# A change to a kernel

A Trainium2 kernel in Tile for eight cores. Each change is traced through the code before it is run; then its result is given, and at the end why.

## The inputs

From the reference program:

~~~python
D_MODEL = 1024
BATCH = 1
SEQ = 512
DEPTH = 2
DEC_BATCH = 1
DEC_SEQ = 256
PAST_LEN = 128
N_META = 16
BLOCK = 128
WINDOW = 128
N_HEADS = 8
N_KV_HEADS = 2
GQA_GROUP = N_HEADS // N_KV_HEADS
HEAD_DIM = 64
Q_DIM = N_HEADS * HEAD_DIM
KV_DIM = N_KV_HEADS * HEAD_DIM
POOL_DIM = D_MODEL // 2
POOL_WINDOWS = (2, 4, 8, 16)
N_POOL_GROUPS = len(POOL_WINDOWS)
POOL_GROUP = POOL_DIM // N_POOL_GROUPS
IN_DIM = Q_DIM + 2 * KV_DIM + POOL_DIM
MIX_DIM = Q_DIM + POOL_DIM
N_FOURIER_GROUPS = 4
FOURIER_GROUP = D_MODEL // N_FOURIER_GROUPS
D_FF = 2816
N_EVEN = (DEPTH + 1) // 2
N_ODD = DEPTH // 2
EPS = 1e-6
NEG_INF = -1e30
kernel_name = "hybrid_bidir_swa_pool_fnet_encoder"
_drawn_inputs = setup_float32
def setup_float32(seed: int = 0) -> dict:
    key = jax.random.key(0)
    ks = jax.random.split(key, 20)
    f32 = jnp.float32
    def nrm(k, shape, scale):
        return jax.random.normal(k, shape, f32) * scale
    def gain(k, shape):
        return 1.0 + 0.02 * jax.random.normal(k, shape, f32)
    return {
        "x_prompt": nrm(ks[0], (BATCH, SEQ, D_MODEL), 1.0),
        "x_sample": nrm(ks[1], (DEC_BATCH, DEC_SEQ, D_MODEL), 1.0),
        "meta_tokens": nrm(ks[2], (N_META, D_MODEL), 1.0),
        "norm_ffn1": gain(ks[3], (DEPTH, D_MODEL)),
        "ffn1_w_gate": nrm(ks[4], (DEPTH, D_MODEL, D_FF), D_MODEL ** -0.5),
        "ffn1_w_up": nrm(ks[5], (DEPTH, D_MODEL, D_FF), D_MODEL ** -0.5),
        "ffn1_w_down": nrm(ks[6], (DEPTH, D_FF, D_MODEL), D_FF ** -0.5),
        "norm_mix": gain(ks[7], (DEPTH, D_MODEL)),
        "w_in_ap": nrm(ks[8], (N_EVEN, D_MODEL, IN_DIM), D_MODEL ** -0.5),
        "attn_sink": nrm(ks[9], (N_EVEN, N_HEADS), 0.5),
        "pool_w": nrm(ks[10], (N_EVEN, N_POOL_GROUPS, POOL_GROUP, POOL_GROUP), POOL_GROUP ** -0.5),
        "pool_scale": gain(ks[11], (N_EVEN, POOL_DIM)),
        "w_out_ap": nrm(ks[12], (N_EVEN, MIX_DIM, D_MODEL), MIX_DIM ** -0.5),
        "w_out_fourier": nrm(ks[13], (N_ODD, D_MODEL, D_MODEL), D_MODEL ** -0.5),
        "norm_ffn2": gain(ks[14], (DEPTH, D_MODEL)),
        "ffn2_w_gate": nrm(ks[15], (DEPTH, D_MODEL, D_FF), D_MODEL ** -0.5),
        "ffn2_w_up": nrm(ks[16], (DEPTH, D_MODEL, D_FF), D_MODEL ** -0.5),
        "ffn2_w_down": nrm(ks[17], (DEPTH, D_FF, D_MODEL), D_FF ** -0.5),
        "norm_final": gain(ks[18], (D_MODEL,)),
    }
def setup_float32(seed=0):
    import zlib
    import numpy as np
    out = dict(_drawn_inputs(seed))
    spreads = {}
    factors = {'norm_ffn1': 5.222,
     'norm_mix': 3.657,
     'attn_sink': 60.352,
     'pool_scale': 5.024,
     'norm_ffn2': 6.078,
     'norm_final': 8.391}
    for name, (base, spread) in spreads.items():
        noise = np.random.default_rng([zlib.crc32(name.encode()), seed]).standard_normal(out[name].shape)
        drawn = base * np.exp(spread * noise) if base else spread * noise
        out[name] = __import__('jax').numpy.asarray(drawn.astype(out[name].dtype))
    for name, factor in factors.items():
        out[name] = (out[name] * factor).astype(out[name].dtype)
    return out
def setup_inputs():
    return {k: jnp.asarray(v).astype(jnp.bfloat16) for k, v in setup_float32(0).items()}
~~~

## The kernel

This version passes the check below.

~~~python
import math
import ml_dtypes
import numpy as np
import concourse.bass as bass
import concourse.tile as tile
from concourse import mybir
BF = mybir.dt.bfloat16
F32 = mybir.dt.float32
I32 = mybir.dt.int32
AF = mybir.ActivationFunctionType
ALU = mybir.AluOpType
ALL = ("core_a", "core_b", "hbm")
GROUPS = [list(range(8))]
EPS = 1e-6
D = 1024
FF = 352
MT = [(0, 128), (128, 128), (256, 96)]
CH = [
    dict(name="P1", seq=0, pos=0, T=256, tiles=[(0, 128), (128, 128)]),
    dict(name="P2", seq=0, pos=256, T=272, tiles=[(0, 128), (128, 128), (256, 16)]),
    dict(name="S", seq=1, pos=0, T=272, tiles=[(0, 128), (128, 128), (256, 16)]),
]
SEQS = [528, 272]
SEQ_TILES = [[(128 * i, min(128, L - 128 * i)) for i in range((L + 127) // 128)] for L in SEQS]
def input_shard_spec():
    return {
        "ffn1_w_gate": (None, None, ALL),
        "ffn1_w_up": (None, None, ALL),
        "ffn1_w_down": (None, ALL, None),
        "ffn2_w_gate": (None, None, ALL),
        "ffn2_w_up": (None, None, ALL),
        "ffn2_w_down": (None, ALL, None),
        "norm_mix": (None, ALL),
        "norm_ffn2": (None, ALL),
        "norm_final": (ALL,),
        "attn_sink": (None, ALL),
        "w_out_ap": (None, None, ALL),
        "w_out_fourier": (None, None, ALL),
    }
def _bf(a):
    return np.ascontiguousarray(np.asarray(a, dtype=np.float64).astype(np.float32).astype(ml_dtypes.bfloat16))
def _dft(n, rows, cols, scale, fn):
    k = (np.outer(rows, cols) % n).astype(np.float64)
    return fn(2 * np.pi * k / n) * scale
def _consts():
    c = {}
    c["ident"] = _bf(np.eye(128))
    p = np.arange(128)[:, None]
    col = np.arange(384)[None, :]
    dist = np.abs(p + 128 - col)
    c["pdist"] = _bf(np.where(dist <= 128, dist.astype(np.float64), 1e36))
    c["slopes"] = np.ascontiguousarray(np.tile((2.0 ** -(np.arange(8) + 1.0))[:, None, None], (1, 128, 1)).astype(np.float32))
    fr = np.arange(256)
    cf = _dft(256, fr, fr, 1.0 / 16.0, np.cos).reshape(2, 128, 256)
    sf = _dft(256, fr, fr, 1.0 / 16.0, np.sin).reshape(2, 128, 256)
    c["dftf"] = _bf(np.stack([cf, sf]).transpose(2, 0, 1, 3))
    for s, L in enumerate(SEQS):
        nt = len(SEQ_TILES[s])
        t = np.zeros((128, nt, 2, L))
        for i, (o, n) in enumerate(SEQ_TILES[s]):
            t[:n, i, 0] = _dft(L, np.arange(o, o + n), np.arange(L), L ** -0.5, np.cos)
            t[:n, i, 1] = -_dft(L, np.arange(o, o + n), np.arange(L), L ** -0.5, np.sin)
        c["dftl%d" % s] = _bf(t)
    nt = sum(len(x) for x in SEQ_TILES)
    pb = np.zeros((8, 128, nt, 144))
    for r in range(8):
        w = (2, 4, 8, 16)[r // 2]
        j = 0
        for s, L in enumerate(SEQS):
            B = np.zeros((L, L))
            for t in range(L):
                lo, hi = max(t - w // 2, 0), min(t + w - w // 2, L)
                B[lo:hi, t] = 1.0 / (hi - lo)
                B[t, t] -= 1.0
            for o, n in SEQ_TILES[s]:
                for q in range(144):
                    t = o - 8 + q
                    if 0 <= t < L:
                        pb[r, :n, j, q] = B[o : o + n, t]
                j += 1
    c["poolb"] = _bf(pb)
    return c
def kernel(tc, ins, outs):
    nc = tc.nc
    cst = {k: nc.inline_tensor(v, name="kc_" + k) for k, v in _consts().items()}
    pools = []
    def pool(name, bufs, psum=False):
        cm = tc.psum_pool(name=name, bufs=bufs) if psum else tc.sbuf_pool(name=name, bufs=bufs)
        pools.append(cm)
        return cm.__enter__()
    P = pool("persist", 1)
    X = pool("xload", 3)
    W = pool("work", 3)
    W2 = pool("work2", 2)
    PG = pool("pg", 2, True)
    PD = pool("pd", 3, True)
    PM = pool("pm", 1, True)
    def dma(out, in_, eng=None):
        return (eng or nc.sync).dma_start(out=out, in_=in_)
    def load(name, shape, dt, src, eng=None, tag=None):
        t = P.tile(shape, dt, name=name, tag=tag, bufs=3) if tag else P.tile(shape, dt, name=name)
        dma(t[:], src, eng)
        return t
    def x_rows(ch, off, n):
        src = ins["x_prompt"] if ch["seq"] == 0 else ins["x_sample"]
        a = ch["pos"] + off
        parts = []
        if a < 16:
            parts.append((0, 16 - a, ins["meta_tokens"][a:16, :]))
            parts.append((16 - a, n - (16 - a), src[0, 0 : a + n - 16, :]))
        else:
            parts.append((0, n, src[0, a - 16 : a - 16 + n, :]))
        return parts
    xt = {}
    def load_x(ci):
        for ti, (o, n) in enumerate(CH[ci]["tiles"]):
            t = X.tile([128, D], BF, name="xt", tag="xt", bufs=8)
            for p0, pn, src in x_rows(CH[ci], o, n):
                dma(t[p0 : p0 + pn, :], src)
            xt[ci, ti] = t
    wg, wu, wd = {}, {}, {}
    def load_w(f, l, which):
        k = (f, l)
        if which == "g":
            wg[k] = load("wg%d%d" % k, [128, 8, FF], BF, ins["ffn%d_w_gate" % f][l].rearrange("(k p) f -> p k f", p=128), tag="wg")
        elif which == "u":
            wu[k] = load("wu%d%d" % k, [128, 8, FF], BF, ins["ffn%d_w_up" % f][l].rearrange("(k p) f -> p k f", p=128), tag="wu")
        else:
            t = P.tile([128, 3, D], BF, name="wd%d%d" % k, tag="wd", bufs=3)
            src = ins["ffn%d_w_down" % f][l]
            dma(t[:, 0:2, :], src[0:256, :].rearrange("(k p) f -> p k f", p=128))
            dma(t[0:96, 2, :], src[256:352, :])
            wd[k] = t
    ident = P.tile([128, 128], BF, name="ident")
    grow = P.tile([8, 128], BF, name="grow")
    growb = P.tile([9, 128], BF, name="growb")
    gcol = P.tile([128, 17], F32, name="gcol")
    grow1 = P.tile([1, 128], BF, name="grow1")
    gcol1 = P.tile([128, 1], F32, name="gcol1")
    tiny = P.tile([1, 2], F32, name="tiny")
    G_MIX, G_F2, G_FIN, G_PS = [8, 9], [10, 11], 12, 13
    load_x(2)
    dma(ident[:], cst["ident"][:, :], nc.scalar)
    dma(grow[:], ins["norm_ffn1"][0].rearrange("(k p) -> k p", p=128), nc.scalar)
    nc.vector.memset(tiny[:], 0.0)
    nc.scalar.activation(tiny[:, 1:2], tiny[:, 0:1], AF.Silu)
    load_w(1, 0, "g")
    load_w(1, 0, "u")
    load_x(1)
    load_w(1, 0, "d")
    load_x(0)
    nc.gpsimd.dma_start(out=growb[0:2, :], in_=ins["norm_mix"][:, :])
    nc.gpsimd.dma_start(out=growb[2:4, :], in_=ins["norm_ffn2"][:, :])
    nc.gpsimd.dma_start(out=growb[4:5, :], in_=ins["norm_final"][:].rearrange("(o p) -> o p", o=1))
    nc.gpsimd.dma_start(out=growb[5:9, :], in_=ins["pool_scale"][0].rearrange("(g p) -> g p", p=128))
    pid_s = nc.sync.partition_id()
    pid_p = nc.tensor.partition_id()
    zeros = P.tile([128, 512], BF, name="zeros")
    nc.vector.memset(zeros[:], 0.0)
    ones = P.tile([128, 1], BF, name="ones")
    nc.vector.memset(ones[:], 1.0)
    hb = [P.tile([128, 8, c["T"] + 4], BF, name="hb" + c["name"]) for c in CH]
    own = [P.tile([128, c["T"] + 4], BF, name="own" + c["name"]) for c in CH]
    send = [P.tile([128, 8, c["T"]], BF, name="send" + c["name"]) for c in CH]
    recv = [P.tile([128, 8, c["T"]], BF, name="recv" + c["name"]) for c in CH]
    h = [P.tile([128, c["T"]], F32, name="h" + c["name"]) for c in CH]
    rbc = [None] * 3
    rtok = [None] * 3
    bg = []
    owner = []
    vt = [P.tile([128, 3], F32, name="v" + c["name"]) for c in CH]
    def drip(n=1):
        for _ in range(min(n, len(bg))):
            bg.pop(0)()
    def flush():
        drip(len(bg))
        del owner[:]
    def merge(old):
        new = bg[:]
        del bg[:]
        while old or new:
            if old:
                bg.append(old.pop(0))
            if new:
                bg.append(new.pop(0))
    def newton(v, r):
        d = {}
        def t(k, dt=F32):
            d[k] = W2.tile([128, 3], dt, name="n" + k, tag="n" + k)
            return d[k]
        def half_step(last):
            def f1():
                y = d["y"]
                nc.vector.tensor_tensor(t("a")[:], y[:], y[:], op=ALU.mult)
            def f2():
                nc.vector.scalar_tensor_tensor(t("b")[:], in0=d["a"][:], scalar=-0.5, in1=v[:], op0=ALU.mult, op1=ALU.mult)
            def f3():
                y = d["y"]
                o = r if last else t("z")
                nc.vector.scalar_tensor_tensor(o[:], in0=d["b"][:], scalar=1.5, in1=y[:], op0=ALU.add, op1=ALU.mult)
                d["y"] = o
            return [f1, f2, f3]
        def g1():
            nc.vector.tensor_single_scalar(t("s", I32)[:], v[:].bitcast(I32), 1, op=ALU.logical_shift_right)
        def g2():
            nc.vector.tensor_scalar(t("y")[:].bitcast(I32), d["s"][:], -1.0, float(0x5F3759DF), op0=ALU.mult, op1=ALU.add)
        return [g1, g2] + half_step(False) + half_step(True)
    def finish_stats(ci):
        owner.append(ci)
        r = W.tile([128, 3], F32, name="rt", tag="rt%d" % ci, bufs=2)
        rh = W.tile([128, 3], BF, name="rh", tag="rh%d" % ci, bufs=2)
        rl = W.tile([128, 3], BF, name="rl", tag="rl%d" % ci, bufs=2)
        rtok[ci] = (r, rh, rl)
        bg.extend(newton(vt[ci], r))
        bg.append(lambda: nc.vector.tensor_copy(rh[:], r[:]))
        bg.append(lambda: nc.vector.tensor_tensor(rl[:], r[:], rh[:], op=ALU.subtract))
    def seed_stats(ci, src):
        bg.append(lambda: nc.vector.tensor_scalar(vt[ci][:], src[:], 1.0 / D, EPS, op0=ALU.mult, op1=ALU.add))
    def prep_gains():
        ps = PM.tile([128, 16], BF, name="psg0", tag="pm")
        nc.tensor.transpose(ps[:, :8], grow[:], ident[:8, :8])
        nc.vector.tensor_copy(gcol[:, :8], ps[:, :8])
    def prep_gains2():
        ps = PM.tile([128, 16], BF, name="psg1", tag="pm")
        nc.tensor.transpose(ps[:, :9], growb[:], ident[:9, :9])
        nc.vector.tensor_copy(gcol[:, 8:17], ps[:, :9])
    sst = [P.tile([128, 3], F32, name="ss" + c["name"]) for c in CH]
    for t in sst:
        nc.vector.memset(t[:], 0.0)
    def pro_square(ci, ti):
        n = CH[ci]["tiles"][ti][1]
        x = xt[ci, ti]
        junk = W2.tile([128, D], BF, name="junk", tag="junk")
        if ci == 2 and ti == 1:
            nc.vector.tensor_tensor_reduce(junk[:n, :], x[:n, :], x[:n, :], 1.0, 0.0, ALU.mult, ALU.add, sst[ci][:n, ti : ti + 1])
        else:
            nc.scalar.activation(junk[:n, :], x[:n, :], AF.Square, accum_out=sst[ci][:n, ti : ti + 1])
    def pro_stats(ci):
        seed_stats(ci, sst[ci])
        finish_stats(ci)
    def pro_transpose(ci, spare=False):
        ch = CH[ci]
        for ti, (o, n) in enumerate(ch["tiles"]):
            x = xt[ci, ti]
            if spare:
                ps = PG.tile([128, 8, 128], BF, name="pst", tag="gu"[ti % 2])
            else:
                ps = PD.tile([128, 8, 128], BF, name="pst", tag="pd")
            for k in range(8):
                nc.tensor.transpose(ps[:, k, :n], x[:n, 128 * k : 128 * k + 128], ident[:n, :n])
            if (ci, ti) != (2, 1):
                nc.vector.tensor_tensor(hb[ci][:, :, o : o + n], ps[:, :, :n], gcol[:, 0:8].unsqueeze(2).broadcast_to([128, 8, n]), op=ALU.mult)
            else:
                for k in range(8):
                    nc.scalar.activation(hb[ci][:, k, o : o + n], ps[:, k, :n], AF.Copy, scale=gcol[:, k : k + 1])
    def pro_resid(ci):
        ch = CH[ci]
        ps2 = PM.tile([128, 512], BF, name="pst2", tag="pm")
        for ti, (o, n) in enumerate(ch["tiles"]):
            nc.tensor.transpose(ps2[:, o : o + n], xt[ci, ti][:n, bass.ds(pid_p * 128, 128)], ident[:n, :n])
        nc.scalar.copy(h[ci][:], ps2[:, : ch["T"]])
    def exchange_rs(ci):
        with tc.collective(replica_groups=GROUPS, shared_outs=[recv[ci][:]], sems=1, stream="c%d" % ci) as cc:
            inc = cc.remote_dma_broadcast_einops(recv[ci][:], send[ci][:], remote_sem=cc.sems[0], rearrange="R p S f -> S p R f")
            cc.wait_inc(cc.sems[0], inc, acquire=[recv[ci][:]])
    def exchange_ag(ci):
        with tc.collective(replica_groups=GROUPS, shared_outs=[hb[ci][:]], sems=1, stream="c%d" % ci) as cc:
            inc = cc.remote_dma_broadcast_einops(hb[ci][:], own[ci][:], remote_sem=cc.sems[0], repeat="R p f -> S p R f")
            cc.wait_inc(cc.sems[0], inc, acquire=[hb[ci][:]])
    relieve = [False]
    def publish1(ci, gain):
        T = CH[ci]["T"]
        sq = W.tile([128, 272], BF, name="sq", tag="sq")
        nc.scalar.activation(sq[:, :T], h[ci][:], AF.Square)
        if relieve[0]:
            nc.scalar.activation(own[ci][:, :T], h[ci][:], AF.Copy, scale=gain)
        else:
            nc.vector.tensor_scalar(own[ci][:, :T], h[ci][:], gain, None, op0=ALU.mult)
        return sq
    def token_sums(tl, sq, dst):
        ps = PM.tile([128, 4], F32, name="pss", tag="pm")
        nt = len(tl)
        full = sum(1 for _, n in tl if n == 128)
        for i, (o, n) in enumerate(tl):
            nc.tensor.matmul(ps[:n, i : i + 1], sq[:, o : o + n], ones[:], start=True, stop=True)
        cp = nc.scalar.copy if relieve[0] else nc.vector.tensor_copy
        cp(dst[:, 0:full], ps[:, :full])
        if full < nt:
            n = tl[-1][1]
            cp(dst[:n, full:nt], ps[:n, full:nt])
    def publish2(ci, sq):
        T = CH[ci]["T"]
        token_sums(CH[ci]["tiles"], sq, own[ci][:, T : T + 4])
        exchange_ag(ci)
    def norm_stats(ci, mix=False):
        T = CH[ci]["T"]
        old = []
        if mix:
            old = bg[:]
            del bg[:]
        else:
            flush()
        sv = W.tile([128, 3], F32, name="nsv", tag="nsv%d" % ci, bufs=2)
        bg.append(lambda: nc.vector.tensor_reduce(sv[:], hb[ci][:, :, T : T + 3].rearrange("p r t -> p t r"), axis=mybir.AxisListType.X, op=ALU.add))
        seed_stats(ci, sv)
        finish_stats(ci)
        merge(old)
    def norm_bc(ci):
        ch = CH[ci]
        if ci in owner:
            flush()
        _, rh, rl = rtok[ci]
        pb = PM.tile([128, 512], F32, name="prb", tag="pm")
        for i, (o, n) in enumerate(ch["tiles"]):
            for j, t in enumerate((rh, rl)):
                nc.tensor.matmul(pb[:, o : o + n], t[:n, i : i + 1].broadcast_to([n, 128]), ident[:n, :n], start=j == 0, stop=j == 1)
        b = W.tile([128, 272], F32, name="rb", tag="rb%d" % ci, bufs=1)
        nc.scalar.copy(b[:, : ch["T"]], pb[:, : ch["T"]])
        rbc[ci] = b
    scl = [0.5] * 3
    def ffn(ci, f, l, late=False, hooks={}, dve_evac=(2, 5), tanh=False):
        scl[ci] = 0.25 if tanh else 0.5
        T = CH[ci]["T"]
        key = (f, l)
        act = W2.tile([128, 3, 272], BF, name="act", tag="act")
        pgs, pus, pds, tg = {}, {}, {}, {}
        def hook(n):
            for fn in hooks.get(n, ()):
                fn()
        def gate(mi):
            m0, mn = MT[mi]
            pgs[mi] = pg = PG.tile([128, 512], F32, name="psg", tag="g")
            for k in range(8):
                nc.tensor.matmul(pg[:mn, :T], wg[key][:, k, m0 : m0 + mn], hb[ci][:, k, :T], start=k == 0, stop=k == 7)
        def up(mi):
            m0, mn = MT[mi]
            pus[mi] = pu = PG.tile([128, 512], F32, name="psu", tag="u")
            for k in range(8):
                nc.tensor.matmul(pu[:mn, :T], wu[key][:, k, m0 : m0 + mn], hb[ci][:, k, :T], start=k == 0, stop=k == 7)
        sg = {}
        def et(mi):
            m0, mn = MT[mi]
            sg[mi] = s = W.tile([128, 272], F32, name="sg", tag="sg")
            t = W.tile([128, 272], F32, name="tg", tag="tg")
            nc.vector.tensor_tensor(t[:mn, :T], pgs[mi][:mn, :T], rbc[ci][:mn, :T], op=ALU.mult)
            drip()
            if tanh:
                tg[mi] = t
                nc.scalar.activation(s[:mn, :T], t[:mn, :T], AF.Tanh, scale=0.5)
            else:
                nc.scalar.activation(s[:mn, :T], t[:mn, :T], AF.Silu)
        def eu(mi):
            m0, mn = MT[mi]
            if tanh:
                u = W.tile([128, 272], F32, name="sg2", tag="sg2")
                nc.vector.scalar_tensor_tensor(u[:mn, :T], in0=sg[mi][:mn, :T], scalar=1.0, in1=tg[mi][:mn, :T], op0=ALU.add, op1=ALU.mult)
                drip()
                sg[mi] = u
            nc.vector.tensor_tensor(act[:mn, mi, :T], pus[mi][:mn, :T], sg[mi][:mn, :T], op=ALU.mult)
            drip()
        def down(m, k0, k1):
            if k0 == 0:
                if m < 3 or m > 4:
                    pds[m] = PD.tile([128, 512], F32, name="psd", tag="pd")
                else:
                    pds[m] = PG.tile([128, 512], F32, name="psd", tag="gu"[m - 3])
            for ki in range(k0, k1):
                kn = MT[ki][1]
                nc.tensor.matmul(pds[m][:, :T], wd[key][:kn, ki, 128 * m : 128 * m + 128], act[:kn, ki, :T], start=ki == 0, stop=ki == 2)
        def evac(m):
            if m in dve_evac:
                nc.vector.tensor_copy(send[ci][:, m, :], pds[m][:, :T])
                drip()
            else:
                nc.scalar.copy(send[ci][:, m, :], pds[m][:, :T])
        gate(0)
        if not late:
            norm_bc(ci)
        hook("g0")
        up(0)
        if late:
            hook("p1")
            gate(1)
            hook("p2")
            norm_bc(ci)
            et(0)
            hook("u0")
            eu(0)
        else:
            et(0)
            hook("u0")
            eu(0)
            gate(1)
        hook("m0")
        up(1)
        et(1)
        hook("u1")
        eu(1)
        hook("m1")
        gate(2)
        et(2)
        hook("g2")
        up(2)
        eu(2)
        hook("m2")
        for m in range(5):
            down(m, 0, 2)
        for m in range(5):
            down(m, 2, 3)
            evac(m)
            hook("d%d" % m)
        for m in range(5, 8):
            down(m, 0, 3)
            evac(m)
            hook("d%d" % m)
        exchange_rs(ci)
        hook("end")
    half = {}
    def reduce_a(ci):
        T = CH[ci]["T"]
        a = W2.tile([128, 4, 272], BF, name="ra", tag="ra", bufs=1)
        nc.vector.tensor_tensor(a[:, :, :T], recv[ci][:, 0:4, :], recv[ci][:, 4:8, :], op=ALU.add)
        drip()
        b = W2.tile([128, 2, 272], BF, name="rb2", tag="rb2", bufs=1)
        nc.vector.tensor_tensor(b[:, :, :T], a[:, 0:2, :T], a[:, 2:4, :T], op=ALU.add)
        drip()
        half[ci] = b
    def reduce_b(ci, kind):
        T = CH[ci]["T"]
        b = half[ci]
        c = W2.tile([128, 272], F32, name="rc", tag="rc", bufs=1)
        nc.vector.tensor_tensor(c[:, :T], b[:, 0, :T], b[:, 1, :T], op=ALU.add)
        drip()
        if kind == "ffn":
            d = W2.tile([128, 272], F32, name="rd", tag="rd", bufs=1)
            nc.vector.scalar_tensor_tensor(d[:, :T], in0=c[:, :T], scalar=scl[ci], in1=rbc[ci][:, :T], op0=ALU.mult, op1=ALU.mult)
            drip()
            nc.vector.tensor_tensor(h[ci][:], h[ci][:], d[:, :T], op=ALU.add)
            drip()
        else:
            nc.vector.tensor_tensor(h[ci][:], h[ci][:], c[:, :T], op=ALU.add)
            drip()
    w_in = P.tile([128, 8, 256], BF, name="w_in")
    w_o = P.tile([128, 8, 128], BF, name="w_o")
    w_pg = P.tile([128, 4, 128], BF, name="w_pg")
    wpl = P.tile([128, 4, 128], BF, name="wpl")
    wplT = P.tile([128, 4, 128], BF, name="wplT")
    negd = P.tile([128, 384], BF, name="negd")
    bias = P.tile([128, 384], F32, name="abias")
    slp1 = P.tile([128, 1], F32, name="slp1")
    sinkb = P.tile([128, 1], BF, name="sinkb")
    sink = P.tile([128, 1], F32, name="sink")
    poolb = P.tile([128, 8, 144], BF, name="poolb")
    sbufs = [P.tile([128, 385], F32, name="s_%d" % i) for i in range(3)]
    def load_mixer():
        wi = ins["w_in_ap"][0]
        offs = [pid_s * 64, (pid_s // 4) * 64 + 512, (pid_s // 4) * 64 + 640, pid_s * 64 + 768]
        for q in range(4):
            dma(w_in[:, :, 64 * q : 64 * q + 64], wi[:, bass.ds(offs[q], 64)].rearrange("(k p) f -> p k f", p=128))
        wo = ins["w_out_ap"][0]
        dma(w_o[0:64, :, :], wo[0:512, :].rearrange("(r p) f -> p r f", p=64))
        dma(w_pg[:], wo[512:1024, :].rearrange("(g p) f -> p g f", p=128))
        dma(wpl[:], ins["pool_w"][0].rearrange("g c d -> c g d"))
        dma(negd[:], cst["pdist"][:, :])
        dma(slp1[:], cst["slopes"][bass.ds(pid_s, 1), :, :].rearrange("o p q -> (o p) q"))
        dma(grow1[:], ins["norm_ffn1"][1:2, bass.ds(pid_s * 128, 128)])
        dma(sinkb[:], ins["attn_sink"][0:1, 0:1].broadcast_to([128, 1]))
        dma(poolb[:], cst["poolb"][bass.ds(pid_s, 1), :, :, :].rearrange("o p t q -> (o p) t q"))
    def prep_mixer():
        pg1 = PD.tile([128, 2], BF, name="pg1", tag="pd")
        nc.tensor.transpose(pg1[:, 0:1], grow1[:], ident[:1, :1])
        nc.vector.tensor_copy(gcol1[:], pg1[:, 0:1])
        nc.vector.tensor_scalar(bias[:], negd[:], slp1[:], None, op0=ALU.mult)
        nc.vector.tensor_scalar(sink[:], sinkb[:], -1.0, None, op0=ALU.mult)
        for s in sbufs:
            nc.vector.tensor_copy(s[:, 384:385], sink[:])
        pt = PD.tile([128, 4, 128], BF, name="wplT", tag="pd")
        for g in range(4):
            nc.tensor.transpose(pt[:, g, :], wpl[:, g, :], ident[:])
        nc.vector.tensor_tensor(wplT[:], pt[:], gcol[:, G_PS : G_PS + 4].unsqueeze(2).broadcast_to([128, 4, 128]), op=ALU.mult)
    def prep_mixer2():
        for hf in range(2):
            pw = PD.tile([128, 4, 128], F32, name="pwc", tag="pd")
            for q in range(4):
                r = 4 * hf + q
                nc.tensor.matmul(pw[64:128, q, :], wplT[:, r // 2, 64 * (r % 2) : 64 * (r % 2) + 64], w_pg[:, r // 2, :], start=True, stop=True)
            nc.scalar.copy(w_o[64:128, 4 * hf : 4 * hf + 4, :], pw[64:128])
    qT = [P.tile([64, L], BF, name="qT%d" % s) for s, L in enumerate(SEQS)]
    kT = [P.tile([64, L], BF, name="kT%d" % s) for s, L in enumerate(SEQS)]
    vu = [[P.tile([128, 128], BF, name="vu%d_%d" % (s, i)) for i in range(len(SEQ_TILES[s]))] for s in range(2)]
    mixT = [P.tile([128, c["T"]], BF, name="mixT" + c["name"]) for c in CH]
    def in_proj(ci):
        ch = CH[ci]
        T, s, pos = ch["T"], ch["seq"], ch["pos"]
        st = {}
        def qk():
            st["pq"] = pq = PD.tile([128, 512], F32, name="pqk", tag="pd")
            for k in range(8):
                nc.tensor.matmul(pq[:, :T], w_in[:, k, 0:128], hb[ci][:, k, :T], start=k == 0, stop=k == 7)
        def v(i):
            o, n = ch["tiles"][i]
            st["v", i] = pv = PD.tile([128, 512], F32, name="pvu", tag="pd")
            for k in range(8):
                nc.tensor.matmul(pv[:n, :128], hb[ci][:, k, o : o + n], w_in[:, k, 128:256], start=k == 0, stop=k == 7)
        def ve(i):
            o, n = ch["tiles"][i]
            nc.scalar.activation(vu[s][(pos + o) // 128][:n, :], st["v", i][:n, :128], AF.Copy, scale=rtok[ci][0][:n, i : i + 1])
        def qke():
            pq = st["pq"]
            nc.vector.scalar_tensor_tensor(qT[s][:, pos : pos + T], in0=pq[0:64, :T], scalar=-0.125, in1=rbc[ci][0:64, :T], op0=ALU.mult, op1=ALU.mult)
            drip()
            nc.vector.tensor_tensor(kT[s][:, pos : pos + T], pq[64:128, :T], rbc[ci][64:128, :T], op=ALU.mult)
            drip()
        return qk, v, ve, qke
    class Attn:
        def __init__(self, s, i):
            self.s, self.i = s, i
            L = SEQS[s]
            self.q0, self.qn = SEQ_TILES[s][i]
            self.k0, self.k1 = max(0, self.q0 - 128), min(L, self.q0 + 256)
            self.kn = self.k1 - self.k0
            self.lo = 384 - self.kn
            self.kts = [j for j in range(len(SEQ_TILES[s])) if self.k0 <= SEQ_TILES[s][j][0] < self.k1]
        def score_pe(self):
            s, qn = self.s, self.qn
            self.ps = PG.tile([128, 512], F32, name="pqk2", tag="g")
            nc.tensor.matmul(self.ps[:qn, : self.kn], qT[s][:, self.q0 : self.q0 + qn], kT[s][:, self.k0 : self.k1], start=True, stop=True)
        def score(self, sb):
            qn, lo = self.qn, self.lo
            c0 = self.k0 - (self.q0 - 128)
            m = W.tile([128, 1], F32, name="am", tag="am")
            nc.vector.tensor_tensor_reduce(sb[:qn, lo:384], self.ps[:qn, : self.kn], bias[:qn, c0 : c0 + self.kn], 1.0, sink[:qn, :], ALU.add, ALU.min, m[:qn, :])
            drip()
            self.pe = W.tile([128, 385], BF, name="ape", tag="ape")
            self.den = W.tile([128, 1], F32, name="aden", tag="aden")
            nc.scalar.activation(self.pe[:qn, lo:385], sb[:qn, lo:385], AF.Exp, bias=m[:qn, :], scale=-1.0, accum_out=self.den[:qn, :])
        def normalize(self):
            qn, lo = self.qn, self.lo
            rec = W.tile([128, 1], F32, name="arec", tag="arec")
            nc.vector.reciprocal(rec[:qn, :], self.den[:qn, :])
            drip()
            self.pn = W.tile([128, 384], BF, name="apn", tag="apn")
            nc.vector.tensor_scalar(self.pn[:qn, lo:384], self.pe[:qn, lo:384], rec[:qn, :], None, op0=ALU.mult)
            drip()
        def flip(self):
            s, qn = self.s, self.qn
            pt = PM.tile([128, 3, 128], BF, name="apt", tag="pm")
            self.pT = W.tile([128, 3, 128], BF, name="apT", tag="apT")
            for a, j in enumerate(self.kts):
                ko, kk = SEQ_TILES[s][j]
                c = self.lo + ko - self.k0
                nc.tensor.transpose(pt[:kk, a, :qn], self.pn[:qn, c : c + kk], ident[:qn, :qn])
            nf = sum(1 for j in self.kts if SEQ_TILES[s][j][1] == 128)
            if nf:
                nc.scalar.copy(self.pT[:, :nf, :qn], pt[:, :nf, :qn])
            if nf < len(self.kts):
                kk = SEQ_TILES[s][self.kts[-1]][1]
                nc.scalar.copy(self.pT[:kk, nf, :qn], pt[:kk, nf, :qn])
        def mix(self):
            s, i, qn, q0 = self.s, self.i, self.qn, self.q0
            self.po = po = PG.tile([128, 512], F32, name="apo", tag="u")
            base = 0 if s == 0 else len(SEQ_TILES[0])
            srcs = [(i, 8, 0, qn)]
            if i > 0:
                srcs.append((i - 1, 136, 0, min(8, qn)))
            if i + 1 < len(SEQ_TILES[s]):
                srcs.append((i + 1, 0, qn - 8, 8))
            for a, (j, b0, o0, w) in enumerate(srcs):
                kk = SEQ_TILES[s][j][1]
                nc.tensor.matmul(po[64:128, o0 : o0 + w], vu[s][j][:kk, 64:128], poolb[:kk, base + j, b0 : b0 + w], start=a == 0, stop=a == len(srcs) - 1)
            for a, j in enumerate(self.kts):
                kk = SEQ_TILES[s][j][1]
                nc.tensor.matmul(po[0:64, :qn], vu[s][j][:kk, 0:64], self.pT[:kk, a, :qn], start=a == 0, stop=a == len(self.kts) - 1)
        def put(self):
            ci = 2 if self.s else (0 if self.i < 2 else 1)
            q0 = self.q0 - CH[ci]["pos"]
            nc.scalar.copy(mixT[ci][:, q0 : q0 + self.qn], self.po[:, : self.qn])
    def mix_ag(ci):
        with tc.collective(replica_groups=GROUPS, shared_outs=[recv[ci][:]], sems=1, stream="c%d" % ci) as cc:
            inc = cc.remote_dma_broadcast_einops(recv[ci][:], mixT[ci][:], remote_sem=cc.sems[0], repeat="R p f -> S p R f")
            cc.wait_inc(cc.sems[0], inc, acquire=[recv[ci][:]])
    def out_proj(ci):
        T = CH[ci]["T"]
        pf = PD.tile([128, 512], F32, name="pso", tag="pd")
        for r in range(8):
            nc.tensor.matmul(pf[:, :T], w_o[:, r, :], recv[ci][:, r, :], start=r == 0, stop=r == 7)
        nc.vector.tensor_tensor(h[ci][:], h[ci][:], pf[:, :T], op=ALU.add)
        drip()
    wf = P.tile([128, 8, 128], BF, name="wf")
    dftf = P.tile([128, 2, 2, 256], BF, name="dftf")
    dftl = [P.tile([128, len(SEQ_TILES[s]), 2, L], BF, name="dftl%d" % s) for s, L in enumerate(SEQS)]
    wcs = P.tile([128, 8, 256], BF, name="wcs")
    ftok = [[P.tile([128, 256], BF, name="ft%d_%d" % (s, i)) for i in range(len(SEQ_TILES[s]))] for s in range(2)]
    def gate_tile(t):
        v = t[:].rearrange("p a b -> p (a b)") if len(t.shape) == 3 else t[:].rearrange("p a b c -> p (a b c)")
        nc.vector.memset(v[0:1, 0:1], 0.0)
    def load_wf():
        gate_tile(wf)
        gate_tile(dftf)
        dma(wf[:], ins["w_out_fourier"][0].rearrange("(k p) f -> p k f", p=128))
        dma(dftf[:], cst["dftf"][:, :, :, :])
    def load_dft(s):
        gate_tile(dftl[s])
        dma(dftl[s][:], cst["dftl%d" % s][:, :, :, :])
    def prep_fourier(cs, m):
        wv = wf[:].rearrange("p (g k) f -> p g k f", k=2)
        ov = wcs[:].rearrange("p (g m) f -> p g m f", m=2)
        pw = PD.tile([128, 4, 128], F32, name="pwf", tag="pd")
        for k in range(2):
            nc.tensor.matmul(pw[:], dftf[:, cs, k, 128 * m : 128 * m + 128], wv[:, :, k, :], start=k == 0, stop=k == 1)
        nc.scalar.copy(ov[:, :, m, 128 * cs : 128 * cs + 128], pw[:])
    def fourier1(ci):
        ch = CH[ci]
        s, pos = ch["seq"], ch["pos"]
        flush()
        for i, (o, n) in enumerate(ch["tiles"]):
            pf = PG.tile([128, 512], F32, name="pf1", tag="g" if i % 2 else "u")
            for k in range(8):
                nc.tensor.matmul(pf[:n, :256], hb[ci][:, k, o : o + n], wcs[:, k, :], start=k == 0, stop=k == 7)
            nc.scalar.activation(ftok[s][(pos + o) // 128][:n, :], pf[:n, :256], AF.Copy, scale=rtok[ci][0][:n, i : i + 1])
    def fourier2(ci):
        ch = CH[ci]
        T, s, pos = ch["T"], ch["seq"], ch["pos"]
        pf = PD.tile([128, 512], F32, name="pf2", tag="pd")
        nt = len(SEQ_TILES[s])
        for i, (o, n) in enumerate(SEQ_TILES[s]):
            for cs in range(2):
                nc.tensor.matmul(pf[:, :T], ftok[s][i][:n, 128 * cs : 128 * cs + 128], dftl[s][:n, i, cs, pos : pos + T], start=i == 0 and cs == 0, stop=i == nt - 1 and cs == 1)
        nc.vector.tensor_tensor(h[ci][:], h[ci][:], pf[:, :T], op=ALU.add)
    fins = [[(16, 128), (144, 112)], [(0, 128), (128, 128), (256, 16)], [(16, 128), (144, 128)]]
    finw = [260, 388, 276]
    fin = [P.tile([128, w], BF, name="fin%d" % i) for i, w in enumerate(finw)]
    finall = [hb[0], P.tile([128, 8, finw[1]], BF, name="fina1"), hb[2]]
    def fin_init():
        for ci in range(3):
            nc.gpsimd.memset(fin[ci][:], 0.0)
    def fin_pub(ci, sq):
        tl = fins[ci]
        nt = len(tl)
        pt = PD.tile([128, 512], BF, name="pft", tag="pd")
        for i, (o, n) in enumerate(tl):
            nc.tensor.transpose(pt[:n, 128 * i : 128 * i + 128], own[ci][:, o : o + n], ident[:])
        full = sum(1 for _, n in tl if n == 128)
        nc.scalar.copy(fin[ci][:, : 128 * full], pt[:, : 128 * full])
        if full < nt:
            n = tl[-1][1]
            nc.scalar.copy(fin[ci][:n, 128 * full : 128 * nt], pt[:n, 128 * full : 128 * nt])
        token_sums(tl, sq, fin[ci][:, 128 * nt : 128 * nt + 4])
        with tc.collective(replica_groups=GROUPS, shared_outs=[finall[ci][:]], sems=1, stream="c%d" % ci) as cc:
            inc = cc.remote_dma_broadcast_einops(finall[ci][:], fin[ci][:], remote_sem=cc.sems[0], repeat="R p f -> S p R f")
            cc.wait_inc(cc.sems[0], inc, acquire=[finall[ci][:]])
    def fin_stats(ci, last=False):
        nt = len(fins[ci])
        r = W.tile([128, 3], F32, name="rf", tag="rf%d" % ci, bufs=1)
        sv = W.tile([128, 3], F32, name="fsv", tag="fsv%d" % ci, bufs=1)
        rtok[ci] = (r, None, None)
        flush()
        bg.append(lambda: nc.vector.tensor_reduce(sv[:, :nt], finall[ci][:, :, 128 * nt : 128 * nt + nt].rearrange("p r t -> p t r"), axis=mybir.AxisListType.X, op=ALU.add))
        if last:
            bg.append(lambda: nc.vector.tensor_scalar(vt[ci][:, :nt], sv[:, :nt], 1.0 / D, EPS, op0=ALU.mult, op1=ALU.add))
            rt = W.tile([128, 3], F32, name="frt", tag="frt%d" % ci, bufs=1)
            bg.append(lambda: nc.scalar.activation(rt[:, :nt], vt[ci][:, :nt], AF.Sqrt))
            bg.append(lambda: nc.vector.reciprocal(r[:, :nt], rt[:, :nt]))
        else:
            bg.append(lambda: nc.vector.tensor_scalar(vt[ci][:, :nt], sv[:, :nt], 1.0 / D, EPS, op0=ALU.mult, op1=ALU.add))
            bg.extend(newton(vt[ci], r))
    def fin_out(ci, engs):
        flush()
        for i, (o, n) in enumerate(fins[ci]):
            ot = X.tile([128, D], BF, name="ot", tag="xt", bufs=8)
            dst = ot[:n].rearrange("p (r f) -> p r f", r=8)
            src = finall[ci][:n, :, 128 * i : 128 * i + 128]
            sc = rtok[ci][0][:n, i : i + 1]
            if engs[i] == "v":
                nc.vector.tensor_scalar(dst, src, sc, None, op0=ALU.mult)
            elif engs[i] == "s":
                nc.scalar.activation(dst[:, 5:8], src[:, 5:8], AF.Copy, scale=sc)
                nc.vector.tensor_scalar(dst[:, 0:5], src[:, 0:5], sc, None, op0=ALU.mult)
            else:
                nc.scalar.activation(dst, src, AF.Copy, scale=sc)
            a0 = CH[ci]["pos"] + o - 16
            dma(outs[CH[ci]["seq"]][0, a0 : a0 + n, :], ot[:n])
    def pub(ci, kind, gain):
        st = {}
        def b():
            reduce_b(ci, "ffn" if kind == "fin" else kind)
        def c():
            st["sq"] = publish1(ci, gain)
        def d():
            publish2(ci, st["sq"])
        def e():
            fin_pub(ci, st["sq"])
        return (lambda: reduce_a(ci)), b, c, (e if kind == "fin" else d)
    def col(i):
        return gcol[:, i : i + 1]
    def later(f, l, q):
        def go():
            k = (f, l)
            d, t = {"g": (wg, "wg"), "u": (wu, "wu"), "d": (wd, "wd")}[q]
            w = 3 if q == "d" else 8
            tile_ = P.tile([128, w, D if q == "d" else FF], BF, name="%s%d%d" % (t, f, l), tag=t, bufs=3)
            nc.vector.memset(tile_[0:1, 0, 0:1], 0.0)
            if q == "d":
                nc.vector.memset(tile_[0:1, 2, 0:1], 0.0)
                src = ins["ffn%d_w_down" % f][l]
                dma(tile_[:, 0:2, :], src[0:256, :].rearrange("(k p) f -> p k f", p=128))
                dma(tile_[0:96, 2, :], src[256:352, :])
            else:
                src = ins["ffn%d_w_%s" % (f, "gate" if q == "g" else "up")][l]
                dma(tile_[:], src.rearrange("(k p) f -> p k f", p=128))
            d[k] = tile_
        return go
    def steady(prev, kind, gain, nxt, load=(), extra={}):
        hk = {}
        if prev is not None:
            a, b, c, d = pub(prev, kind, gain)
            hk = {"u1": [a] + list(load), "g2": [b], "m2": [c], "d1": [d]}
        if nxt is not None:
            hk["u0"] = [lambda: norm_stats(nxt)]
        for k, v in extra.items():
            hk[k] = hk.get(k, []) + v
        return hk
    def table(fn):
        nc.scalar.activation(tiny[:, 1:2], tiny[:, 0:1], fn)
    def warm(n):
        ps = PM.tile([128, 512], F32, name="pwarm", tag="pm")
        for _ in range(n):
            nc.tensor.matmul(ps[:], zeros[:, 0:128], zeros[:], start=True, stop=True)
    A = [Attn(0, i) for i in range(5)] + [Attn(1, i) for i in range(3)]
    turn = {t: k for k, t in enumerate((5, 6, 7, 4, 3, 2, 1, 0))}
    def seq(*fns):
        def go():
            for f in fns:
                f()
        return go
    def S(t):
        return lambda: A[t].score(sbufs[turn[t] % 3])
    def K(t):
        return lambda: A[t].score_pe()
    def Z(t):
        return lambda: A[t].normalize()
    def F(t):
        return lambda: A[t].flip()
    def N(t):
        return seq(A[t].normalize, A[t].flip)
    def hot(n):
        def go():
            for _ in range(n):
                ps = PD.tile([128, 512], F32, name="phot", tag="pd")
                nc.tensor.matmul(ps[:], zeros[:, 0:128], zeros[:], start=True, stop=True)
        return go
    def M(t):
        return lambda: A[t].mix()
    def U(t):
        return lambda: A[t].put()
    def NS(ci):
        return lambda: norm_stats(ci)
    def NB(ci):
        return lambda: norm_bc(ci)
    def MA(ci):
        return lambda: mix_ag(ci)
    def mixed(ci, first, gain):
        st = {}
        def c():
            st["sq"] = publish1(ci, gain)
        return (lambda: first(ci)), c, (lambda: publish2(ci, st["sq"]))
    def early(prev, kind, gain, extra={}, last="g2"):
        a, b, c, d = pub(prev, kind, gain)
        hk = {"u0": [a], "m0": [b], "u1": [c], last: [d]}
        for k, v in extra.items():
            hk[k] = hk.get(k, []) + v
        return hk
    def run():
        warm(7)
        for c in range(3):
            nc.gpsimd.memset(own[c][:], 0.0)
        for i in range(3):
            pro_square(2, i)
        prep_gains()
        pro_transpose(2)
        pro_stats(2)
        warm(3)
        ffn(2, 1, 0, late=True, hooks={
            "u0": [lambda: pro_resid(2), lambda: pro_square(1, 0), lambda: pro_square(1, 1)], "m0": [lambda: pro_transpose(1)],
            "u1": [lambda: pro_square(1, 2), lambda: pro_stats(1)],
            "m1": [lambda: pro_resid(1)], "m2": [load_mixer, later(2, 0, "g")]}, dve_evac=(1, 3, 5, 7))
        a, b, c, d = pub(2, "ffn", col(G_MIX[0]))
        hk = {
            "g0": [prep_gains2, lambda: pro_square(0, 0), lambda: pro_square(0, 1)],
            "u0": [a, b, later(2, 0, "u"), later(2, 0, "d")], "m0": [c],
            "u1": [lambda: pro_stats(0)], "g2": [d, lambda: table(AF.Exp)],
            "m2": [lambda: pro_transpose(0, True)], "d2": [lambda: norm_stats(2, mix=True)],
            "d5": [lambda: pro_resid(0)], "d6": [prep_mixer]}
        for q in (3, 4, 7):
            hk["d%d" % q] = [lambda: drip(2)]
        ffn(1, 1, 0, late=True, hooks=hk)
        fin_init()
        pieces = [(cs, m) for cs in range(2) for m in range(2)]
        ip = [in_proj(c) for c in range(3)]
        o, oc, od = zip(*[mixed(c, out_proj, col(G_F2[0])) for c in range(3)])
        a, b, c, d = pub(1, "ffn", col(G_MIX[0]))
        qk, v, ve, qke = ip[2]
        vs = [f for i in range(3) for f in (lambda i=i: v(i), lambda i=i: ve(i))]
        relieve[0] = True
        ffn(0, 1, 0, tanh=True, dve_evac=(), hooks={
            "g0": [qk, NB(2), qke], "u0": vs + [K(5), a], "m0": [S(5), K(6), b],
            "u1": [Z(5), S(6), c, load_wf], "m1": [F(5), K(7), Z(6), S(7)],
            "g2": [F(6), M(5), U(5), d, Z(7)], "m2": [M(6), U(6), F(7)],
            "d1": [M(7), U(7), MA(2)], "d2": [NS(1), drip], "d3": [lambda: drip(2)], "d4": [lambda: drip(2), prep_mixer2],
            "d5": [lambda: drip(2)], "d6": [lambda: drip(2)]})
        a, b, c, d = pub(0, "ffn", col(G_MIX[0]))
        qk1, v1, ve1, qke1 = ip[1]
        qk1()
        norm_bc(1)
        qke1()
        out_proj(2)
        oc[2]()
        v1(0)
        ve1(0)
        K(4)()
        K(3)()
        S(4)()
        v1(1)
        ve1(1)
        od[2]()
        v1(2)
        ve1(2)
        S(3)()
        Z(4)()
        a()
        F(4)()
        Z(3)()
        hot(2)()
        M(4)()
        U(4)()
        F(3)()
        b()
        c()
        hot(2)()
        M(3)()
        U(3)()
        norm_stats(2)
        d()
        hot(2)()
        qk0, v0, ve0, qke0 = ip[0]
        vs0 = [f for i in range(2) for f in (lambda i=i: v0(i), lambda i=i: ve0(i))]
        ffn(2, 2, 0, late=True, tanh=True, dve_evac=(), hooks={
            "g0": [lambda: norm_stats(0, mix=True)], "u0": [qk0], "m0": [NB(0), qke0] + vs0 + [K(2)], "u1": [S(2)],
            "m1": [K(1), S(1), Z(2)],
            "g2": [F(2), K(0), S(0), Z(1)], "m2": [M(2), U(2), MA(1), F(1), Z(0)],
            "d1": [M(1), U(1), F(0)], "d3": [M(0), U(0), MA(0)], "d6": [o[1], oc[1]], "d7": [od[1]]})
        relieve[0] = False
        table(AF.Silu)
        prep_fourier(*pieces[0])
        prep_fourier(*pieces[1])
        out_proj(0)
        oc[0]()
        a, b, c, d = pub(2, "ffn", gcol1[:])
        a()
        prep_fourier(*pieces[2])
        norm_stats(1)
        od[0]()
        flush()
        prep_fourier(*pieces[3])
        b()
        c()
        ffn(1, 2, 0, late=True, hooks={
            "u1": [d, later(1, 1, "g"), later(1, 1, "u")], "m1": [NS(0)]})
        ffn(0, 2, 0, hooks=steady(1, "ffn", gcol1[:], 2, load=[later(1, 1, "d"), later(2, 1, "g")]))
        ffn(2, 1, 1, hooks=steady(0, "ffn", gcol1[:], 1, load=[later(2, 1, "u")]))
        ffn(1, 1, 1, hooks=steady(2, "ffn", col(G_MIX[1]), 0, load=[lambda: load_dft(1), later(2, 1, "d")]))
        f2, fc, fd = zip(*[mixed(c, fourier2, col(G_F2[1])) for c in range(3)])
        ffn(0, 1, 1, hooks=early(1, "ffn", col(G_MIX[1]), extra={
            "g0": [NS(2)], "u1": [lambda: load_dft(0)], "m1": [lambda: fourier1(2)], "m2": [f2[2], fc[2]],
            "d0": [fd[2]], "d3": [NS(1)]}))
        fourier1(1)
        norm_stats(2)
        a, b, c, d = pub(0, "ffn", col(G_MIX[1]))
        ffn(2, 2, 1, late=True, hooks={
            "g0": [a, b, c], "u0": [d], "g2": [NS(0)], "m2": [lambda: fourier1(0)],
            "d1": [f2[1], fc[1]], "d3": [f2[0], fd[1]], "d5": [fc[0]]})
        fd[0]()
        norm_stats(1)
        hot(4)()
        a, b, c, d = pub(2, "fin", col(G_FIN))
        ffn(1, 2, 1, late=True, hooks={"p1": [flush], "p2": [a], "u0": [b], "m0": [c], "u1": [NS(0)], "d0": [d]})
        hk = steady(1, "fin", col(G_FIN), None)
        hk["d3"] = hk.pop("d1")
        hk["m1"] = [lambda: fin_stats(2)]
        hk["d5"] = [lambda: fin_out(2, "vv")]
        ffn(0, 2, 1, hooks=hk)
        table(AF.Sqrt)
        a, b, c, d = pub(0, "fin", col(G_FIN))
        flush()
        a()
        b()
        c()
        d()
        fin_stats(1, last=True)
        fin_out(1, "ava")
        fin_stats(0, last=True)
        fin_out(0, "vs")
    ET = mybir.EngineType
    with tc.manual_schedule(engines={ET.PE, ET.Activation, ET.DVE}):
        run()
    for cm in reversed(pools):
        cm.__exit__(None, None, None)
~~~

## The check

Each version is built for the chip and then run in the instruction-level simulator with its race detector on. The run must end, and the outputs must be finite and agree with the reference within bounds. A version can fail by a data race, a semaphore race, a deadlock, NaN or inf, wrong values, a read of memory that it has not written, or a refusal by the build. The simulator fills memory that was never written with NaN and refuses most reads of bytes that still belong to an earlier tile. Tile gives a tile its slot at its first write; tiles of one tag take their slots in the order in which the code first writes them, while other ready work may be reordered; a deadlock over slots is found when the kernel is built.

## Change 1, to the kernel above

~~~diff
--- before.py
+++ after.py
@@ -318,7 +318,7 @@
         nc.scalar.copy(b[:, : ch["T"]], pb[:, : ch["T"]])
         rbc[ci] = b
     scl = [0.5] * 3
-    def ffn(ci, f, l, late=False, hooks={}, dve_evac=(2, 5), tanh=False):
+    def ffn(ci, f, l, scaled=False, late=False, hooks={}, dve_evac=(2, 5), tanh=False):
         scl[ci] = 0.25 if tanh else 0.5
         T = CH[ci]["T"]
         key = (f, l)
@@ -354,6 +354,11 @@
             if tanh:
                 u = W.tile([128, 272], F32, name="sg2", tag="sg2")
                 nc.vector.scalar_tensor_tensor(u[:mn, :T], in0=sg[mi][:mn, :T], scalar=1.0, in1=tg[mi][:mn, :T], op0=ALU.add, op1=ALU.mult)
+                drip()
+                sg[mi] = u
+            elif scaled:
+                u = W.tile([128, 272], F32, name="sg2", tag="sg2")
+                nc.vector.scalar_tensor_tensor(u[:mn, :T], in0=sg[mi][:mn, :T], scalar=scl[ci], in1=rbc[ci][:mn, :T], op0=ALU.mult, op1=ALU.mult)
                 drip()
                 sg[mi] = u
             nc.vector.tensor_tensor(act[:mn, mi, :T], pus[mi][:mn, :T], sg[mi][:mn, :T], op=ALU.mult)
@@ -649,13 +654,39 @@
         with tc.collective(replica_groups=GROUPS, shared_outs=[finall[ci][:]], sems=1, stream="c%d" % ci) as cc:
             inc = cc.remote_dma_broadcast_einops(finall[ci][:], fin[ci][:], remote_sem=cc.sems[0], repeat="R p f -> S p R f")
             cc.wait_inc(cc.sems[0], inc, acquire=[finall[ci][:]])
-    def fin_stats(ci, last=False):
+    identf = P.tile([128, 128], F32, name="identf")
+    gfin = P.tile([128, 128], BF, name="gfin")
+    def fin_init2():
+        nc.vector.memset(gfin[0:1, 0:1], 0.0)
+        dma(gfin[:], ins["norm_final"][:].rearrange("(o p) -> o p", o=1).broadcast_to([128, 128]))
+        nc.scalar.copy(identf[:], ident[:])
+    def fin_tail(ci):
+        tl = fins[ci]
+        nt = len(tl)
+        acc = fin[ci][:].bitcast(F32)
+        pts = []
+        for i, (o, n) in enumerate(tl):
+            pt = PG.tile([128, 512], F32, name="ptl", tag="gu"[i % 2])
+            nc.tensor.matmul(pt[:n, :128], h[ci][:, o : o + n], identf[:], start=True, stop=False)
+            pts.append(pt)
+        for i, (o, n) in enumerate(tl):
+            for r in range(8):
+                nc.tensor.matmul(pts[i][:n, :128], recv[ci][:, r, o : o + n], ident[:], start=False, stop=r == 7)
+        for i, (o, n) in enumerate(tl):
+            j = W2.tile([128, D], BF, name="junk", tag="junk")
+            nc.scalar.activation(j[:n, :128], pts[i][:n, :128], AF.Square, accum_out=acc[:n, 64 * nt + i : 64 * nt + i + 1])
+            nc.vector.tensor_tensor(fin[ci][:n, 128 * i : 128 * i + 128], pts[i][:n, :128], gfin[:n, :], op=ALU.mult)
+        with tc.collective(replica_groups=GROUPS, shared_outs=[finall[ci][:]], sems=1, stream="c%d" % ci) as cc:
+            inc = cc.remote_dma_broadcast_einops(finall[ci][:], fin[ci][:], remote_sem=cc.sems[0], repeat="R p f -> S p R f")
+            cc.wait_inc(cc.sems[0], inc, acquire=[finall[ci][:]])
+    def fin_stats(ci, last=False, f32=False):
         nt = len(fins[ci])
         r = W.tile([128, 3], F32, name="rf", tag="rf%d" % ci, bufs=1)
         sv = W.tile([128, 3], F32, name="fsv", tag="fsv%d" % ci, bufs=1)
         rtok[ci] = (r, None, None)
         flush()
-        bg.append(lambda: nc.vector.tensor_reduce(sv[:, :nt], finall[ci][:, :, 128 * nt : 128 * nt + nt].rearrange("p r t -> p t r"), axis=mybir.AxisListType.X, op=ALU.add))
+        part = finall[ci][:].bitcast(F32)[:, :, 64 * nt : 65 * nt] if f32 else finall[ci][:, :, 128 * nt : 128 * nt + nt]
+        bg.append(lambda: nc.vector.tensor_reduce(sv[:, :nt], part.rearrange("p r t -> p t r"), axis=mybir.AxisListType.X, op=ALU.add))
         if last:
             bg.append(lambda: nc.vector.tensor_scalar(vt[ci][:, :nt], sv[:, :nt], 1.0 / D, EPS, op0=ALU.mult, op1=ALU.add))
             rt = W.tile([128, 3], F32, name="frt", tag="frt%d" % ci, bufs=1)
@@ -877,7 +908,7 @@
         norm_stats(2)
         a, b, c, d = pub(0, "ffn", col(G_MIX[1]))
         ffn(2, 2, 1, late=True, hooks={
-            "g0": [a, b, c], "u0": [d], "g2": [NS(0)], "m2": [lambda: fourier1(0)],
+            "g0": [a, b, c, fin_init2], "u0": [d], "g2": [NS(0)], "m2": [lambda: fourier1(0)],
             "d1": [f2[1], fc[1]], "d3": [f2[0], fd[1]], "d5": [fc[0]]})
         fd[0]()
         norm_stats(1)
@@ -888,17 +919,14 @@
         hk["d3"] = hk.pop("d1")
         hk["m1"] = [lambda: fin_stats(2)]
         hk["d5"] = [lambda: fin_out(2, "vv")]
-        ffn(0, 2, 1, hooks=hk)
+        ffn(0, 2, 1, hooks=hk, scaled=True)
         table(AF.Sqrt)
-        a, b, c, d = pub(0, "fin", col(G_FIN))
         flush()
-        a()
-        b()
-        c()
-        d()
         fin_stats(1, last=True)
-        fin_out(1, "ava")
-        fin_stats(0, last=True)
+        fin_out(1, "vva")
+        hot(8)()
+        fin_tail(0)
+        fin_stats(0, last=True, f32=True)
         fin_out(0, "vs")
     ET = mybir.EngineType
     with tc.manual_schedule(engines={ET.PE, ET.Activation, ET.DVE}):
~~~

### Trace

1. The hunks in order.
 - `ffn` gains `scaled=False` ahead of `late`.
 - `eu` gains an `elif scaled` branch that writes `u` (W tag `sg2`, F32 [128,272]).
 - New persist tiles are `identf` F32 [128,128] and `gfin` BF [128,128], filled by `fin_init2`.
 - `fin_tail` uses PG tags `g`/`u`, W2 tag `junk`, `fin[0]` viewed as F32, and stream `c0`.
 - `fin_stats` gains an `f32` view of `finall`.
 - `fin_init2` joins the `g0` hook of `ffn(2, 2, 1)`.
 - `ffn(0, 2, 1)` runs scaled; `pub(0, "fin")` and its four calls are gone; `fin_out(1, "vva")` and `hot(8)` come in.

2. Signature: could `scaled` capture an old positional argument? Every printed call gives three positionals and names the rest (`late=True`, `hooks=`, `dve_evac=`, `tanh=True`), so none shifts.

3. Algebra of `scaled`. Before, `reduce_b` computed h += 0.5 · rbc · Σ recv. Now `u = sg * scl[ci] * rbc` enters `act`, with `scl[0] = 0.5` because `tanh` is false. `act` has the token on its free axis, `rbc[0]` holds the token factor on every partition, and the down product is linear in `act`, so each partial carries 0.5·r. `rbc[0]` exists: `late` is false, so `norm_bc(ci)` runs right after `gate(0)`, before `et(0)`/`eu(0)`. For mi=0, 1 and 2, mn is 128, 128 and 96, all starting at partition 0. Tag `sg2` has 3 slots, and each tile dies at the multiply into `act`. The factor is applied once, since `reduce_b(0)` is gone.

4. Is `h[0]` final apart from this FFN? `f2[0]` runs `fourier2(0)` in hook `d3` of `ffn(2, 2, 1)`, earlier, and no `reduce_b(0)` is pending. The sum in `fin_tail` is therefore the full residual.

5. Matmul shapes. For (16,128): lhsT `h[0][:, 16:144]` is [128,128], rhs `identf` is [128,128], and the output is the token-major transpose. For (144,112): columns 144 to 256 of a 256-wide tile, with output [112,128]. Both operands of this product are F32. The eight following products use BF16 `recv[0][:, r, o:o+n]` and `ident`. Each output is 128 fp32, inside one bank.

6. Two accumulation groups are open at once: do they share a bank? Tile 0 has tag `g` and tile 1 tag `u`, so they are different slots. Live PSUM tiles do not share banks, and PG 4 + PD 3 + PM 1 = 8 banks. The first product of each group carries `start=True`, r = 0..7 carry `start=False`, and r = 7 stops. As the Trainium skill's PSUM page says, a first matmul clears the bits of its own bank only, so neither group disturbs the other.

7. Slots for `ptl`: earlier `g`/`u` holders are gate/up tiles read by `et`/`eu` and `psd` for m=3 and 4 read by `evac`. All those reads are issued before `fin_tail`. `hot(8)` rotates the PD slots; they were last used by downs evacuated in `evac(5..7)`, also issued earlier. No wait cycle appears.

8. ACT Square and DVE multiply both read `pts[i]`. Could the bank collide? Two engines on one bank would be an error, but Tile tracks same-bank pairs of two engines and serialises them. The removal of `reduce_a`/`publish1` takes no hand-written wait away, since neither holds one.

9. `acc` bounds. `fin[0]` is 260 BF = 520 bytes = 130 F32. With nt=2 the columns are 128 and 129, bytes 512 to 520; the data columns end at byte 512. Rows 112–127 of column 129 are not written by the Square, but `fin_init` memset all of `fin[0]`, so they hold 0. `finall[0] = hb[0]` is [128,8,260], as F32 [128,8,130]; the slice 128:130 has width nt=2, matching `sv[:, :2]`. The receiver reduces eight partial sums, each over 128 own channels: the full 1024. Zero rows give sqrt(EPS), finite.

10. The F32 pair travels as BF16 columns. A low half can look like a BF16 NaN pattern. The copy is a same-dtype DMA and nothing printed does arithmetic on those halves as BF16: `fin_out` reads only columns `128*i : 128*i+128`, up to 256. Whether the simulator inspects values inside the collective is not visible.

11. Gain. `norm_final` is sharded over all eight cores, so `ins["norm_final"][:]` has 128 entries, as the load into `growb[4:5, :]` shows. Broadcast over partitions, `gfin[p, d]` multiplies channel d of token rows. It replaces `gcol[:, 12]`, the same values in the transposed layout. `gfin` is written in `fin_init2`, in the `g0` hook of `ffn(2, 2, 1)`, before `fin_tail`; `identf` likewise. The DVE multiply has one PSUM and one SBUF input, which is legal.

12. Tables: Square runs after `table(AF.Sqrt)`; the old `publish1(0)` also ran Square there, and loads are placed for any activation that needs one. `accum_out` is F32.

13. Exchange on `c0`: the remote writes go into `hb[0]`, whose last readers are the gate/up matmuls of `ffn(0, 2, 1)`. The collective declares it in `shared_outs`, as the removed `fin_pub(0)` did. PE reads `recv[0]` only after `acquire=[recv[ci][:]]` of `exchange_rs(0)`. Stream order is the same on each core.

14. Order at the end: `fin_out(1, "vva")` waits for `finall[1]`, sent in hook `d3`, before the RS of chunk 0. `"vva"` has three letters for three tiles. DVE and ACT wait there and then reach `fin_tail`; nothing chunk 1 needs comes after. No cycle.

15. Space, bytes per partition rounded up to 32. FFN weights 52224; ident, gains, zeros, statistics and other small tiles 2528; hb 12992; own 1696; send and recv 25600; h 3200; w_in/w_o/w_pg/wpl/wplT 9216; negd, bias, poolb 4608; sbufs 4704; q/k 3200; vu 2048; mixT 1600; wf, dftf 4096; dftl 13824; wcs, ftok 8192; fin 1920; fina1 6208: sum 157856. X adds 16384, W 23008, W2 13120, making 210368. The new 512 + 256 give 211136, below about 208 KiB, the usable size in the Trainium skill's SBUF page, by about 1,700 bytes. It fits on this count.

16. Precision: residual and partials now add in F32 PSUM, and the squares are F32; both are tighter than the BF16 tree. Rounding of `act` with its extra factor is relative, so harmless.

17. Weighing: no fault was reached. The riskiest new access is the F32 sum kept in `fin[0]` and read back through a bitcast of `hb[0]`; `part = finall[ci][:].bitcast(F32)[:, :, 64 * nt : 65 * nt]` meets exactly the bytes `acc` wrote. Residual doubts are the narrow space margin and value checks on BF16-viewed bits. The forecast is a pass.

Verdict before the run: it passes the check (chance of passing: 77 in 100).

### Result

The version produced NaN or inf.

~~~text
concourse.bass_interp.WorkerFailure: Worker process crashed during simulation: 1 (exit code 1), 2 (exit code 1), 3 (exit code 1), 6 (exit code 1), 8 (exit code 1)
Worker 1 raised bass_rust.NonfiniteError: fin0_229 has 2 nan elements, 0.006009615384615385%
(The other workers' errors are in this exception's `raised`, and on stderr.)
~~~

## Trying a fix

Step 10 named the hazard. `fin0_229` is `fin[0]`, whose 128 · 260 BF16 elements make 2 equal to 0.006009615 %. `acc` stores F32 sums there, so low halves with all-ones exponent bits are counted as NaN. Worker 1's numbers; the other four workers' errors are not printed.

~~~diff
--- before.py
+++ after.py
@@ -664,5 +664,5 @@
         tl = fins[ci]
         nt = len(tl)
-        acc = fin[ci][:].bitcast(F32)
+        acc = sst[ci]
         pts = []
         for i, (o, n) in enumerate(tl):
@@ -675,10 +675,11 @@
         for i, (o, n) in enumerate(tl):
             j = W2.tile([128, D], BF, name="junk", tag="junk")
-            nc.scalar.activation(j[:n, :128], pts[i][:n, :128], AF.Square, accum_out=acc[:n, 64 * nt + i : 64 * nt + i + 1])
+            nc.scalar.activation(j[:n, :128], pts[i][:n, :128], AF.Square, accum_out=acc[:n, i : i + 1])
             nc.vector.tensor_tensor(fin[ci][:n, 128 * i : 128 * i + 128], pts[i][:n, :128], gfin[:n, :], op=ALU.mult)
+            nc.vector.tensor_copy(fin[ci][:n, 128 * nt + i : 128 * nt + i + 1], acc[:n, i : i + 1])
         with tc.collective(replica_groups=GROUPS, shared_outs=[finall[ci][:]], sems=1, stream="c%d" % ci) as cc:
             inc = cc.remote_dma_broadcast_einops(finall[ci][:], fin[ci][:], remote_sem=cc.sems[0], repeat="R p f -> S p R f")
             cc.wait_inc(cc.sems[0], inc, acquire=[finall[ci][:]])
-    def fin_stats(ci, last=False, f32=False):
+    def fin_stats(ci, last=False):
         nt = len(fins[ci])
         r = W.tile([128, 3], F32, name="rf", tag="rf%d" % ci, bufs=1)
@@ -686,5 +687,5 @@
         rtok[ci] = (r, None, None)
         flush()
-        part = finall[ci][:].bitcast(F32)[:, :, 64 * nt : 65 * nt] if f32 else finall[ci][:, :, 128 * nt : 128 * nt + nt]
+        part = finall[ci][:, :, 128 * nt : 128 * nt + nt]
         bg.append(lambda: nc.vector.tensor_reduce(sv[:, :nt], part.rearrange("p r t -> p t r"), axis=mybir.AxisListType.X, op=ALU.add))
         if last:
@@ -927,5 +928,5 @@
         hot(8)()
         fin_tail(0)
-        fin_stats(0, last=True, f32=True)
+        fin_stats(0, last=True)
         fin_out(0, "vs")
     ET = mybir.EngineType
~~~

The sums stay F32 in `sst[0]`, free since `pro_stats(0)`, and enter `fin[0]` as BF16 values in columns 256 and 257, so no half word of an F32 travels. The receiver reads those columns as the other chunks do. No space is added. Rounding each of eight partial sums to BF16 matches the removed `token_sums` path. What remains is a value or race fault in the new tail that the NaN stop hid. Chance of passing: 88 in 100.

The patched version passed the check.

The run confirms that the check accepts the new tail with its sums sent as BF16 numbers; it was not run on a chip. The patch removes the bit patterns that the check reported and keeps the F32 matmuls, the `scaled` branch and the order. It gives up F32 precision for the sums in transit. One correction: "low halves with all-ones exponent bits are counted as NaN" also takes in the two infinities, whose mantissa is zero.

## Why change 1 failed

The finiteness test judged the bytes of `fin[0]` as BF16, the tile's own dtype, although an F32 view wrote them, as the count over the whole BF16 tile shows. The reader is likely the broadcast of `fin[ci][:]`. Before the change, the copy in `token_sums` converted each F32 sum from PSUM to a real BF16 number.

On a chip only the checker objects: the send is a same-dtype byte copy, and the receiver reads the same words as F32.

The trace in hindsight. Step 10 reached the place, then closed on "nothing printed does arithmetic on those halves as BF16" and set the value check aside as "not visible". That assumed a finiteness check looks only at arithmetic, though the printed check lists NaN or inf as a failure of its own, beside wrong values.

Counting would have shown the size of that risk before the run: steps 5 and 9 already had rows 128 and 112, so 240 low halves per core. With 254 of 65536 patterns being BF16 NaNs, about 0.39 %, and low halves taken as evenly spread, the 1920 draws on eight cores made one somewhere close to certain.

Step 17 named the riskiest access correctly and kept a doubt about value checks, but the question it settled was only whether the bytes match in `part`, which they do. The pass of the patched version does not contradict the space count in step 15.

To carry over. When a change carries F32 words inside a BF16 tile through a bitcast, ask whether any access takes those bytes at the BF16 dtype, a broadcast included, and count how many low halves could read as NaN: the simulator's finiteness check judged these bytes as BF16, whatever view wrote them.
